# A change to a kernel

A Trainium2 kernel in Tile. Each change is traced through the code before it is run; then its result is given, and at the end why.

## The inputs

From the reference program:

~~~python
D_MODEL = 2048
BATCH = 1
SEQ = 256
DEPTH = 1
CHUNK = 64
POOL_WINDOWS = (2, 4, 8, 16)
POOL_WIDTH = D_MODEL // 2
POOL_GROUP = POOL_WIDTH // len(POOL_WINDOWS)
RET_HEADS = 8
RET_QK_DIM = 128
RET_V_DIM = 256
RET_QK_WIDTH = RET_HEADS * RET_QK_DIM
RET_V_WIDTH = RET_HEADS * RET_V_DIM
D_FF = 5632
CONV_WIDTH = 3
ROPE_BASE = 10000.0
RMS_EPS = 1e-6
GN_EPS = 1e-5
IN_SPLITS = (POOL_WIDTH, RET_QK_WIDTH, RET_QK_WIDTH, RET_V_WIDTH, RET_V_WIDTH, D_MODEL, D_MODEL)
IN_WIDTH = POOL_WIDTH + 2 * RET_QK_WIDTH + 2 * RET_V_WIDTH + 2 * D_MODEL
kernel_name = "hybrid_pool_retention_convglu_block"
_drawn_inputs = setup_inputs
def setup_inputs(seed: int = 0) -> dict:
    key = jax.random.key(seed)
    ks = jax.random.split(key, 16)
    f32 = jnp.float32
    def w(k, shape, fan_in):
        return jax.random.normal(k, shape, f32) * (fan_in ** -0.5)
    def gain(k, shape):
        return 1.0 + 0.02 * jax.random.normal(k, shape, f32)
    return {
        "x": jax.random.normal(ks[0], (BATCH, SEQ, D_MODEL), f32),
        "norm_mix": gain(ks[1], (DEPTH, D_MODEL)),
        "w_in": w(ks[2], (DEPTH, D_MODEL, IN_WIDTH), D_MODEL),
        "w_pool_group": w(ks[3], (DEPTH, len(POOL_WINDOWS), POOL_GROUP, POOL_GROUP), POOL_GROUP),
        "pool_scale": gain(ks[4], (DEPTH, POOL_WIDTH)),
        "w_pool_proj": w(ks[5], (DEPTH, POOL_WIDTH, D_MODEL), POOL_WIDTH),
        "ret_gn_gain": gain(ks[6], (DEPTH, RET_V_WIDTH)),
        "w_ret_proj": w(ks[7], (DEPTH, RET_V_WIDTH, D_MODEL), RET_V_WIDTH),
        "w_out": w(ks[8], (DEPTH, D_MODEL, D_MODEL), D_MODEL),
        "norm_ffn": gain(ks[9], (DEPTH, D_MODEL)),
        "w_up": w(ks[10], (DEPTH, D_MODEL, 2 * D_FF), D_MODEL),
        "conv_w": w(ks[11], (DEPTH, CONV_WIDTH, D_FF), CONV_WIDTH),
        "conv_b": 0.02 * jax.random.normal(ks[12], (DEPTH, D_FF), f32),
        "w_down": w(ks[13], (DEPTH, D_FF, D_MODEL), D_FF),
        "norm_final": gain(ks[14], (D_MODEL,)),
    }
def setup_inputs(seed=0):
    import zlib
    import numpy as np
    out = dict(_drawn_inputs(seed))
    spreads = {}
    factors = {'norm_mix': 3.345,
     'pool_scale': 22.078,
     'ret_gn_gain': 26.801,
     'norm_ffn': 13.707,
     'conv_b': 20.036,
     'norm_final': 7.745}
    for name, (base, spread) in spreads.items():
        noise = np.random.default_rng([zlib.crc32(name.encode()), seed]).standard_normal(out[name].shape)
        drawn = base * np.exp(spread * noise) if base else spread * noise
        out[name] = __import__('jax').numpy.asarray(drawn.astype(out[name].dtype))
    for name, factor in factors.items():
        out[name] = (out[name] * factor).astype(out[name].dtype)
    return out
~~~

## The kernel

This version passes the check below.

~~~python
from collections import deque
from contextlib import ExitStack
import concourse.bass as bass
import concourse.tile as tile
from concourse import mybir
from concourse._compat import with_exitstack
F32 = mybir.dt.float32
F32R = mybir.dt.float32r
BF16 = mybir.dt.bfloat16
I32 = mybir.dt.int32
AF = mybir.ActivationFunctionType
ALU = mybir.AluOpType
PSUM = bass.MemoryType.PSUM
P = 128
D = 2048
T = 256
TB = 2
KT = D // P
NB = 512
HEADS = 8
DV = 256
FF = 5632
NFF = FF // P
CHUNK = 64
WINDOWS = (2, 4, 8, 16)
RMS_EPS = 1e-6
GN_EPS = 1e-5
UNIT = 2048
WARM = 10
C_NFFN = 0
C_GN = 16
C_PSC = 32
C_CONVW = 40
C_CONVB = C_CONVW + 3 * NFF
C_END = C_CONVB + NFF
@with_exitstack
def tile_block(ctx: ExitStack, tc: tile.TileContext, ins, out):
    nc = tc.nc
    pe, act, dve, sp = nc.tensor, nc.scalar, nc.vector, nc.sync
    const = ctx.enter_context(tc.tile_pool(name="const", bufs=1))
    units = ctx.enter_context(tc.tile_pool(name="units", bufs=17))
    wraw = ctx.enter_context(tc.tile_pool(name="wraw", bufs=3))
    wsplit = ctx.enter_context(tc.tile_pool(name="wsplit", bufs=3))
    tmp = ctx.enter_context(tc.tile_pool(name="tmp", bufs=7))
    small = ctx.enter_context(tc.tile_pool(name="small", bufs=2))
    acc = ctx.enter_context(tc.tile_pool(name="acc", bufs=2, space=PSUM))
    aux = ctx.enter_context(tc.tile_pool(name="aux", bufs=4, space=PSUM))
    counter = [0]
    def nm(base):
        counter[0] += 1
        return f"{base}_{counter[0]}"
    def unit(dt=F32):
        return units.tile([P, UNIT], dt, tag="u", name=nm("u"))
    def t2k(n=512, dt=F32):
        return tmp.tile([P, n], dt, tag="t2k", name=nm("t"), padded_shape=[P, 512])
    def acc_pair():
        a = acc.tile([P, 2 * NB], F32, tag="acc", name=nm("acc"))
        return [a[:, i * NB : (i + 1) * NB] for i in range(2)]
    def aux_tile():
        return aux.tile([P, NB], F32, tag="aux", name=nm("aux"))
    def plain(ap):
        return ap.bitcast(F32)
    def split(hi, lo, src):
        act.activation(hi, src, AF.Copy)
        dve.tensor_tensor(lo, src, plain(hi), ALU.subtract)
    def split_scaled(hi, lo, src, scale):
        act.activation(hi, src, AF.Copy, scale=scale)
        dve.scalar_tensor_tensor(lo, src, scale, plain(hi), ALU.mult, ALU.subtract)
    def mm3(o, ah, al, bh, bl, start, stop):
        pe.matmul(o, ah, bh, start=start, stop=False)
        pe.matmul(o, ah, bl, start=False, stop=False)
        pe.matmul(o, al, bh, start=False, stop=stop)
    def load_split(src):
        raw = wraw.tile([P, 2048], F32, tag="raw", name=nm("raw"))
        sp.dma_start(raw, src)
        got = []
        for h in range(2):
            r = raw[:, h * 1024 : (h + 1) * 1024]
            hi = wsplit.tile([P, 1024], F32R, tag="hi", name=nm("hi"))
            lo = wsplit.tile([P, 1024], F32R, tag="lo", name=nm("lo"))
            split(hi, lo, r)
            got.append((hi, lo))
        return got
    def rsqrt(v, n):
        y = small.tile([P, n], F32, tag=f"rs_y{n}", name=nm("y"))
        q = small.tile([P, n], F32, tag=f"rs_q{n}", name=nm("q"))
        yi, vi = y.bitcast(I32), v.bitcast(I32)
        dve.tensor_scalar(yi, vi, 1, None, ALU.logical_shift_right)
        dve.tensor_scalar(yi, yi, -1.0, float(0x5F3759DF), ALU.mult, ALU.add)
        for _ in range(3):
            dve.tensor_tensor(q, y, y, ALU.mult)
            dve.tensor_tensor(q, q, v, ALU.mult)
            dve.tensor_scalar(q, q, -0.5, 1.5, ALU.mult, ALU.add)
            dve.tensor_tensor(y, y, q, ALU.mult)
        return y
    side = deque()
    def tick():
        if side:
            side.popleft()()
    def flush():
        while side:
            side.popleft()()
    front = const.tile([P, KT + T], F32, tag="front", name="front")
    nmix = front[:, :KT]
    xt = [unit() for _ in range(2)]
    NB_P, NB_Q, NB_K, NB_V, NB_GR, NB_SP, NB_SR = 0, 2, 4, 6, 10, 14, 18
    raws = {0: wraw.tile([P, 2048], F32, tag="raw", name=nm("raw"))}
    pieces = ((0, 1), (1, 1)) + tuple((k, 2) for k in range(2, KT, 2))
    def x_piece(k, n):
        return front[:, KT:] if k == 0 else xt[k // 8][:, (k % 8) * T : (k % 8 + n) * T]
    def w_piece(k, n):
        return raws[k // 4][:, k % 4 * NB : (k % 4 + n) * NB]
    def load_x(k, n):
        if k == 0:
            return sp.dma_start(front, ins["xt"][:, : KT + T])
        return sp.dma_start(x_piece(k, n), ins["xt"][:, KT + k * T : KT + (k + n) * T])
    def load_w(k, n, eng):
        return eng.dma_start(w_piece(k, n), ins["w_in"][NB_Q * 4 + k // 4][:, k % 4 * NB : (k % 4 + n) * NB])
    for k, n in pieces[:3]:
        tc.keep_in_program_order(load_x(k, n))
        tc.keep_in_program_order(load_w(k, n, sp if k else act))
    warm = const.tile([P, NB], BF16, tag="warm", name="warm")
    dve.memset(warm, 0.0)
    warm_a = small.tile([P, 1], F32, tag="warm_a", name="warm_a", bufs=1)
    act.activation(warm_a, warm[:, :1], AF.Copy)
    warm_ps = aux_tile()
    for _ in range(WARM):
        pe.matmul(warm_ps, warm[:, :P], warm, start=True, stop=True)
    uh = [unit(F32R) for _ in range(2)]
    ul = [unit(F32R) for _ in range(2)]
    def kview(pair, kt):
        return pair[kt // 8][:, (kt % 8) * T : (kt % 8 + 1) * T]
    first = {}
    for k0, n in pieces:
        g, at = divmod(k0, 4)
        if k0 > 2:
            if at == 0:
                raws[g] = wraw.tile([P, 2048], F32, tag="raw", name=nm("raw"))
            load_x(k0, n)
            load_w(k0, n, sp)
        x2, w2 = x_piece(k0, n), w_piece(k0, n)
        for j in range(n):
            k = k0 + j
            split_scaled(kview(uh, k), kview(ul, k), x2[:, j * T : (j + 1) * T], nmix[:, k : k + 1])
        if at % 2 == 0:
            hi = wsplit.tile([P, 1024], F32R, tag="hi", name=nm("hi"))
            lo = wsplit.tile([P, 1024], F32R, tag="lo", name=nm("lo"))
            first[g, at // 2] = (hi, lo)
        for j in range(n):
            o = slice((at + j) % 2 * NB, ((at + j) % 2 + 1) * NB)
            split(hi[:, o], lo[:, o], w2[:, j * NB : (j + 1) * NB])
    trig = const.tile([P, 2 * TB * 64], F32, tag="trig", name="trig")
    ident = const.tile([P, P], F32, tag="ident", name="ident")
    vecs = const.tile([P, C_END], F32, tag="vecs", name="vecs")
    ssq1 = small.tile([P, TB, 4], F32, tag="ssq1", name="ssq1", bufs=1)
    trig_r = const.tile([P, 2 * TB * 64], F32, tag="trig_r", name="trig_r")
    r1 = []
    def vec(c):
        return vecs[:, c : c + 1]
    ones = const.tile([P, P], F32, tag="ones", name="ones")
    dve.memset(ones, 1.0)
    def rms(ssq):
        v = small.tile([P, TB], F32, tag="rmsv", name=nm("v"))
        dve.tensor_scalar(v, ssq, 1.0 / D, RMS_EPS, ALU.mult, ALU.add)
        return rsqrt(v, TB)
    def x_squares(tb):
        xs = unit()
        sp.dma_start(xs, ins["x"][tb])
        for c in range(4):
            junk = t2k()
            act.activation(junk, xs[:, c * NB : (c + 1) * NB], AF.Square, accum_out=ssq1[:, tb, c : c + 1])
    def x_rms():
        sp.dma_start(trig, ins["trig"])
        sp.dma_start(ident, ins["ident"])
        sp.dma_start(vecs, ins["vecs"])
        ss = small.tile([P, TB], F32, tag="ss", name="ss1")
        dve.tensor_reduce(ss, ssq1, mybir.AxisListType.X, ALU.add)
        r1.append(rms(ss))
        for tb in range(TB):
            t = slice(tb * 128, (tb + 1) * 128)
            dve.tensor_scalar(trig_r[:, t], trig[:, t], r1[0][:, tb : tb + 1], None, ALU.mult)
    def product(src, start, nk, lhs_h, lhs_l, ready=None, bank=None):
        ps = [bank() for _ in range(TB)] if bank else acc_pair()
        for g in range(nk // 4):
            halves = [ready[g, 0], ready[g, 1]] if ready else load_split(src[start + g])
            for hf, (wh, wl) in enumerate(halves):
                for j in range(2):
                    kt = g * 4 + hf * 2 + j
                    s = slice(j * NB, (j + 1) * NB)
                    for tb in range(TB):
                        ah = lhs_h(kt)[:, tb * P : (tb + 1) * P]
                        al = lhs_l(kt)[:, tb * P : (tb + 1) * P]
                        mm3(ps[tb], ah, al, wh[:, s], wl[:, s], kt == 0, kt == nk - 1)
            tick()
        return ps
    def z_block(nb, ready=None, bank=None):
        return product(ins["w_in"], nb * 4, KT, lambda k: kview(uh, k), lambda k: kview(ul, k), ready, bank)
    def rotary_block(nb, qk, base, late=False, ready=None, bank=None):
        def rotate(tb, ps):
            cos = trig_r[:, tb * 128 : tb * 128 + 64].unsqueeze(1).unsqueeze(1).broadcast_to([P, 4, 2, 64])
            sin = trig_r[:, tb * 128 + 64 : tb * 128 + 128].unsqueeze(1).unsqueeze(1).broadcast_to([P, 4, 2, 64])
            v = ps.rearrange("p (h s d) -> p h s d", h=4, s=2)
            a, b, r = t2k(), t2k(), t2k()
            av, bv, rv = (x.rearrange("p (h s d) -> p h s d", h=4, s=2) for x in (a, b, r))
            dve.tensor_tensor(av, v, cos, ALU.mult)
            dve.tensor_tensor(bv, v, sin, ALU.mult)
            dve.tensor_tensor(rv[:, :, 0, :], av[:, :, 0, :], bv[:, :, 1, :], ALU.subtract)
            dve.tensor_tensor(rv[:, :, 1, :], av[:, :, 1, :], bv[:, :, 0, :], ALU.add)
            return r
        def rotate_both():
            rs = [rotate(tb, ps) for tb, ps in enumerate(pss)]
            def turn():
                pts = [aux_tile() for _ in range(TB)]
                for pt, r in zip(pts, rs):
                    for i in range(4):
                        pe.transpose(pt[:, i * P : (i + 1) * P], r[:, i * P : (i + 1) * P], ident)
                for tb, pt in enumerate(pts):
                    dst = [
                        x.rearrange("p (h t) -> p h t", t=T)[:, base : base + 4, tb * P : (tb + 1) * P] for x in qk
                    ]
                    split(dst[0], dst[1], pt.rearrange("p (h t) -> p h t", t=P))
            side.append(turn)
        pss = z_block(nb, ready, bank)
        if late:
            side.append(rotate_both)
        else:
            rotate_both()
    def scaled_split_block(nb, hi, lo, col):
        for tb, ps in enumerate(z_block(nb)):
            s = slice(tb * 1024 + col, tb * 1024 + col + NB)
            split_scaled(hi[:, s], lo[:, s], ps, r1[0][:, tb : tb + 1])
    def gate_block(nb, dst, width, col, func):
        for tb, ps in enumerate(z_block(nb)):
            s = slice(tb * width + col, tb * width + col + NB)
            act.activation(dst[:, s], ps, func, scale=r1[0][:, tb : tb + 1])
    ret_h = [unit(F32R) for _ in range(2)]
    ret_l = [unit(F32R) for _ in range(2)]
    def retention(half, qk, vh, vl):
        dec = unit()
        sp.dma_start(dec[:, : 4 * 384], ins["decay"][:, half * 4 * 384 : (half + 1) * 4 * 384])
        o_all = unit()
        mv = small.tile([P, 8, 2], F32, tag="mv", name=nm("mv"))
        scores = {}
        def score(hd):
            q3 = [x[:, hd * T : (hd + 1) * T] for x in qk]
            k3 = [x[:, (4 + hd) * T : (5 + hd) * T] for x in qk]
            ps = aux_tile()
            mm3(ps[:, :T], k3[0][:, :P], k3[1][:, :P], q3[0], q3[1], True, True)
            mm3(ps[:, T : T + P], k3[0][:, P:], k3[1][:, P:], q3[0][:, P:], q3[1][:, P:], True, True)
            s = t2k(384, F32)
            sh = t2k(384, F32R)
            sl = t2k(384, F32R)
            dve.tensor_tensor(s, ps[:, :384], dec[:, hd * 384 : (hd + 1) * 384], ALU.mult)
            split(sh, sl, s)
            scores[hd] = (sh, sl)
        def output(hd):
            sh, sl = scores.pop(hd)
            po = aux_tile()
            v0 = slice(hd * DV, (hd + 1) * DV)
            v1 = slice(1024 + hd * DV, 1024 + (hd + 1) * DV)
            mm3(po[:, :DV], sh[:, :P], sl[:, :P], vh[:, v0], vl[:, v0], True, True)
            mm3(po[:, DV:], sh[:, P : 2 * P], sl[:, P : 2 * P], vh[:, v0], vl[:, v0], True, False)
            mm3(po[:, DV:], sh[:, 2 * P :], sl[:, 2 * P :], vh[:, v1], vl[:, v1], False, True)
            for tb in range(TB):
                st = small.tile([P, 6], F32, tag="st", name=nm("st"))
                dve.bn_stats(st, po[:, tb * DV : (tb + 1) * DV])
                dve.bn_aggr(mv[:, hd * 2 + tb, :], st)
            ov = o_all.rearrange("p (b h e) -> p b h e", b=TB, h=4)
            act.activation(ov[:, :, hd, :], po.rearrange("p (b e) -> p b e", b=TB), AF.Copy)
        side.append(lambda: score(0))
        for hd in range(1, 4):
            side.append(lambda hd=hd: (score(hd), output(hd - 1)))
        side.append(lambda: output(3))
        return o_all, mv
    def group_norm(half, o_all, mv, sg):
        got = []
        def scale():
            var = small.tile([P, 8], F32, tag="var", name=nm("var"))
            dve.tensor_scalar(var, mv[:, :, 1], GN_EPS, None, ALU.add)
            got.append(rsqrt(var, 8))
        def apply(hd):
            rg = got[0]
            for tb in range(TB):
                i = hd * 2 + tb
                s = slice(tb * 1024 + hd * DV, tb * 1024 + (hd + 1) * DV)
                dve.tensor_scalar(o_all[:, s], o_all[:, s], mv[:, i, 0:1], rg[:, i : i + 1], ALU.subtract, ALU.mult)
                dve.tensor_tensor(o_all[:, s], o_all[:, s], sg[:, s], ALU.mult)
        def turn(heads):
            pts = [aux_tile() for _ in heads]
            for pt, hd in zip(pts, heads):
                for c in range(2):
                    for tb in range(TB):
                        ct = hd * 2 + c
                        pe.transpose(
                            pt[:, c * T + tb * P : c * T + (tb + 1) * P],
                            o_all[:, tb * 1024 + ct * P : tb * 1024 + (ct + 1) * P],
                            ident,
                        )
            for pt, hd in zip(pts, heads):
                for c in range(2):
                    ct = half * 8 + hd * 2 + c
                    split_scaled(kview(ret_h, ct), kview(ret_l, ct), pt[:, c * T : (c + 1) * T], vec(C_GN + ct))
        side.append(lambda: (scale(), apply(0)))
        side.append(lambda: apply(1))
        side.append(lambda: apply(2))
        side.append(lambda: (turn((0, 1)), apply(3)))
        side.append(lambda: None)
        side.append(lambda: turn((2, 3)))
    for _ in range(KT // 4 + 2):
        side.append(lambda: None)
    side.append(lambda: x_squares(0))
    side.append(lambda: x_squares(1))
    side.append(x_rms)
    for half in range(2):
        qk = [unit(F32R), unit(F32R)]
        if half == 0:
            rotary_block(NB_Q, qk, 0, late=True, ready=first, bank=aux_tile)
            rotary_block(NB_K, qk, 4, late=True)
        else:
            rotary_block(NB_Q + half, qk, 0)
            rotary_block(NB_K + half, qk, 4)
        vh, vl = unit(F32R), unit(F32R)
        for c in range(2):
            scaled_split_block(NB_V + 2 * half + c, vh, vl, c * NB)
        flush()
        o_all, mv = retention(half, qk, vh, vl)
        sg = unit()
        for c in range(2):
            gate_block(NB_GR + 2 * half + c, sg, 1024, c * NB, AF.Silu)
        flush()
        group_norm(half, o_all, mv, sg)
    ph, pl = unit(F32R), unit(F32R)
    for c in range(2):
        scaled_split_block(NB_P + c, ph, pl, c * NB)
    flush()
    cnt = const.tile([P, 4, 16], F32, tag="cnt", name="cnt")
    sp.dma_start(cnt, ins["invcnt"])
    pm_raw = wraw.tile([P, 2048], F32, tag="raw", name="pm_raw")
    sp.dma_start(pm_raw[:, : 4 * 384], ins["poolmat"])
    pm = unit(F32R)
    act.activation(pm[:, : 4 * 384], pm_raw[:, : 4 * 384], AF.Copy)
    wg_raw = wraw.tile([P, 2048], F32, tag="raw", name="wg_raw")
    sp.dma_start(wg_raw, ins["w_pool_group"])
    wg_h, wg_l = unit(F32R), unit(F32R)
    split(wg_h, wg_l, wg_raw)
    mix_h, mix_l = unit(F32R), unit(F32R)
    pooled = {}
    def pool(g):
        m0 = pm[:, g * 384 : g * 384 + T]
        m1 = pm[:, g * 384 + T : (g + 1) * 384]
        ps = aux_tile()
        for c in range(2):
            ct = g * 2 + c
            for x in (ph, pl):
                pe.matmul(
                    ps[:, c * T : (c + 1) * T], x[:, ct * P : (ct + 1) * P], m0, start=x is ph, stop=False
                )
            for x in (ph, pl):
                pe.matmul(
                    ps[:, c * T + P : (c + 1) * T],
                    x[:, 1024 + ct * P : 1024 + (ct + 1) * P],
                    m1,
                    start=False,
                    stop=x is pl,
                )
        s = t2k()
        sv, pv = (x.rearrange("p (c t) -> p c t", c=2) for x in (s, ps))
        dve.tensor_scalar(s, ps, 1.0 / WINDOWS[g], None, ALU.mult)
        dve.tensor_tensor(sv[:, :, :16], pv[:, :, :16], cnt[:, g : g + 1, :].broadcast_to([P, 2, 16]), ALU.mult)
        pooled[g] = (t2k(512, F32R), t2k(512, F32R))
        split(pooled[g][0], pooled[g][1], s)
    def mix(g):
        xh, xl = pooled.pop(g)
        ps = aux_tile()
        for m in range(2):
            for k in range(2):
                w = slice((g * 2 + k) * T + m * P, (g * 2 + k) * T + (m + 1) * P)
                x = slice(k * T, (k + 1) * T)
                mm3(ps[:, m * T : (m + 1) * T], wg_h[:, w], wg_l[:, w], xh[:, x], xl[:, x], k == 0, k == 1)
        for m in range(2):
            dt = g * 2 + m
            split_scaled(
                mix_h[:, dt * T : (dt + 1) * T],
                mix_l[:, dt * T : (dt + 1) * T],
                ps[:, m * T : (m + 1) * T],
                vec(C_PSC + dt),
            )
    side.append(lambda: pool(0))
    for g in range(1, 4):
        side.append(lambda g=g: (pool(g), mix(g - 1)))
    side.append(lambda: mix(3))
    sgp = [unit(), unit()]
    sgr = [unit(), unit()]
    for base, dst in ((NB_SP, sgp), (NB_SR, sgr)):
        for nb in range(4):
            gate_block(base + nb, dst[nb // 2], 1024, (nb % 2) * NB, AF.Sigmoid)
    flush()
    mg_h = [unit(F32R) for _ in range(2)]
    mg_l = [unit(F32R) for _ in range(2)]
    for nb in range(4):
        psp = product(
            ins["w_pool_proj"],
            nb * 2,
            8,
            lambda k: mix_h[:, k * T : (k + 1) * T],
            lambda k: mix_l[:, k * T : (k + 1) * T],
        )
        cols = [slice(tb * 1024 + (nb % 2) * NB, tb * 1024 + (nb % 2 + 1) * NB) for tb in range(TB)]
        gated = [t2k() for _ in range(TB)]
        for tb in range(TB):
            dve.tensor_tensor(gated[tb], psp[tb], sgp[nb // 2][:, cols[tb]], ALU.mult)
        psr = product(ins["w_ret_proj"], nb * 4, KT, lambda k: kview(ret_h, k), lambda k: kview(ret_l, k))
        for tb in range(TB):
            a, b = gated[tb], t2k()
            dve.tensor_tensor(b, psr[tb], sgr[nb // 2][:, cols[tb]], ALU.mult)
            dve.tensor_tensor(a, a, b, ALU.add)
        def turn(merged=gated, nb=nb):
            pts = [aux_tile() for _ in range(TB)]
            for pt, a in zip(pts, merged):
                for c in range(4):
                    pe.transpose(pt[:, c * P : (c + 1) * P], a[:, c * P : (c + 1) * P], ident)
            n0 = (nb % 2) * 4
            for tb, pt in enumerate(pts):
                dst = [
                    x[nb // 2].rearrange("p (k t) -> p k t", t=T)[:, n0 : n0 + 4, tb * P : (tb + 1) * P]
                    for x in (mg_h, mg_l)
                ]
                split(dst[0], dst[1], pt.rearrange("p (c t) -> p c t", t=P))
        side.append(turn)
    ht = [unit(F32R) for _ in range(4)]
    def hview(kt):
        return ht[kt // 4][:, (kt % 4) * 2 * T : (kt % 4 + 1) * 2 * T]
    ssq2 = small.tile([P, TB, 4], F32, tag="ssq2", name="ssq2", bufs=1)
    h = [unit() for _ in range(TB)]
    for tb in range(TB):
        sp.dma_start(h[tb], ins["x"][tb])
    def h_squares(nb):
        for tb in range(TB):
            junk = t2k()
            s = slice(nb * NB, (nb + 1) * NB)
            act.activation(junk, h[tb][:, s], AF.Square, accum_out=ssq2[:, tb, nb : nb + 1])
    def turn_h(nb):
        pts = [aux_tile() for _ in range(2)]
        for c in range(4):
            ct = nb * 4 + c
            for tb in range(TB):
                o = c % 2 * T + tb * P
                pe.transpose(pts[c // 2][:, o : o + P], h[tb][:, ct * P : (ct + 1) * P], ident)
        for c in range(4):
            ct = nb * 4 + c
            o = slice(c % 2 * T, (c % 2 + 1) * T)
            split_scaled(hview(ct)[:, :T], hview(ct)[:, T:], pts[c // 2][:, o], vec(C_NFFN + ct))
    for nb in range(4):
        ps = product(ins["w_out"], nb * 4, KT, lambda k: kview(mg_h, k), lambda k: kview(mg_l, k))
        s = slice(nb * NB, (nb + 1) * NB)
        for tb in range(TB):
            dve.tensor_tensor(h[tb][:, s], ps[tb], h[tb][:, s], ALU.add)
        side.append(lambda nb=nb: turn_h(nb))
        side.append(lambda nb=nb: h_squares(nb))
    rb = const.tile([P, T], F32, tag="rb", name="rb")
    def norm2():
        ss = small.tile([P, TB], F32, tag="ss", name="ss")
        dve.tensor_reduce(ss, ssq2, mybir.AxisListType.X, ALU.add)
        r2 = rms(ss)
        pb = aux_tile()
        for tb in range(TB):
            dg = tmp.tile([P, P], F32, tag="dg", name=nm("dg"), bufs=1)
            dve.tensor_scalar(dg, ident, r2[:, tb : tb + 1], None, ALU.mult)
            pe.matmul(pb[:, tb * P : (tb + 1) * P], ones, dg, start=True, stop=True)
        dve.tensor_copy(rb, pb[:, :T])
    side.append(norm2)
    ah = [unit(F32R) for _ in range((NFF + 7) // 8)]
    al = [unit(F32R) for _ in range((NFF + 7) // 8)]
    for j in range(NFF):
        o = acc_pair()
        w2 = [load_split(ins["w_up"][2 * j + half]) for half in range(2)]
        def wide(half, hf):
            for i in range(8):
                kt = hf * 8 + i
                pe.matmul(o[half], w2[half][hf][0][:, i * P : (i + 1) * P], hview(kt), start=kt == 0, stop=False)
                if i % 4 == 3:
                    tick()
        def narrow(half, hf):
            for i in range(8):
                kt = hf * 8 + i
                wl = w2[half][hf][1][:, i * P : (i + 1) * P]
                pe.matmul(o[half][:, :T], wl, hview(kt)[:, :T], start=False, stop=kt == KT - 1)
        if j == 0:
            for hf in range(2):
                for part in (wide, narrow):
                    for half in range(2):
                        part(half, hf)
        else:
            for half in range(2):
                for part in (wide, narrow):
                    for hf in range(2):
                        part(half, hf)
        small_part, gu = t2k(), t2k()
        for half in range(2):
            act.activation(small_part[:, half * T : (half + 1) * T], o[half][:, T:], AF.Copy)
        for half in range(2):
            h2 = slice(half * T, (half + 1) * T)
            dve.tensor_tensor(gu[:, h2], o[half][:, :T], small_part[:, h2], ALU.add)
        gv = gu.rearrange("p (s t) -> p s t", s=2)
        dve.tensor_tensor(gv, gv, rb.unsqueeze(1).broadcast_to([P, 2, T]), ALU.mult)
        g, u = gu[:, :T], gu[:, T:]
        c = t2k(T)
        w = [vec(C_CONVW + i * NFF + j) for i in range(3)]
        dve.tensor_scalar(c, g, w[2], None, ALU.mult)
        dve.scalar_tensor_tensor(c[:, 1:], g[:, : T - 1], w[1], c[:, 1:], ALU.mult, ALU.add)
        dve.scalar_tensor_tensor(c[:, 2:], g[:, : T - 2], w[0], c[:, 2:], ALU.mult, ALU.add)
        act.activation(c, c, AF.Silu, bias=vec(C_CONVB + j))
        dve.tensor_tensor(c, c, u, ALU.mult)
        s = slice((j % 8) * T, (j % 8 + 1) * T)
        split(ah[j // 8][:, s], al[j // 8][:, s], c)
    gf = unit()
    sp.dma_start(gf, ins["norm_final"].broadcast_to([P, D]))
    ssq3 = small.tile([P, TB, 5], F32, tag="ssq3", name="ssq3", bufs=1)
    part = small.tile([P, TB], F32, tag="part", name="part", bufs=1)
    def residual(tb, nb, ps):
        n = NB // 2 if nb == 3 else NB
        g = t2k() if nb == 3 else h[tb][:, nb * NB : (nb + 1) * NB]
        a = None
        for c in range(0, NB, n):
            s = slice(nb * NB + c, nb * NB + c + n)
            dve.tensor_tensor(h[tb][:, s], ps[:, c : c + n], h[tb][:, s], ALU.add)
            junk = t2k()
            i = nb + c // n
            act.activation(junk[:, :n], h[tb][:, s], AF.Square, accum_out=ssq3[:, tb, i : i + 1])
        for c in range(0, NB, n):
            s = slice(nb * NB + c, nb * NB + c + n)
            if c:
                a = small.tile([P, 1], F32, tag="fin0", name=nm("fin"))
                dve.tensor_scalar(a, ssq3[:, tb, 3:4], 1.0 / D, part[:, tb : tb + 1], ALU.mult, ALU.add)
            dve.tensor_tensor(g[:, c : c + n], h[tb][:, s], gf[:, s], ALU.mult)
        return g, a
    def finish(tb, last, a):
        v, y, q = (small.tile([P, 1], F32, tag=f"fin{i}", name=nm("fin")) for i in range(1, 4))
        act.activation(y, ssq3[:, tb, 4:5], AF.Sqrt, scale=1.0 / D, bias=a)
        dve.tensor_scalar(v, ssq3[:, tb, 4:5], 1.0 / D, a, ALU.mult, ALU.add)
        r = small.tile([P, 1], F32, tag="fin_r", name=nm("r"))
        dve.reciprocal(y, y)
        dve.tensor_scalar(q, y, y, v, ALU.mult, ALU.mult)
        dve.tensor_scalar(q, q, -0.5, 1.5, ALU.mult, ALU.add)
        dve.tensor_tensor(r, y, q, ALU.mult)
        for nb in range(4):
            s = slice(nb * NB, (nb + 1) * NB)
            g = last if nb == 3 else h[tb][:, s]
            o = t2k()
            if nb:
                dve.tensor_scalar(o, g, r, None, ALU.mult)
            else:
                act.activation(o, g, AF.Copy, scale=r)
            (sp if nb else act).dma_start(out[tb * P : (tb + 1) * P, s], o)
    for nb in range(3):
        ps = product(ins["w_down"], nb * 11, NFF, lambda k: kview(ah, k), lambda k: kview(al, k))
        for tb in range(TB):
            residual(tb, nb, ps[tb])
    for tb in range(TB):
        dve.tensor_reduce(part[:, tb : tb + 1], ssq3[:, tb, :3], mybir.AxisListType.X, ALU.add)
    dve.tensor_scalar(part, part, 1.0 / D, RMS_EPS, ALU.mult, ALU.add)
    act.activation(warm_a, part[:, :1], AF.Sqrt)
    LAST = 8
    ps = [acc_pair()[0] for _ in range(TB)]
    held = []
    for g in range(NFF // 4):
        if g * 4 >= NFF - LAST and g == NFF // 4 - 1:
            raw = wraw.tile([P, 2048], F32, tag="raw", name=nm("raw"))
            sp.dma_start(raw, ins["w_down"][33 + g])
            hi, lo = unit(F32R), unit(F32R)
            halves = []
            for h2 in range(2):
                s = slice(h2 * 1024, (h2 + 1) * 1024)
                split(hi[:, s], lo[:, s], raw[:, s])
                halves.append((hi[:, s], lo[:, s]))
        else:
            halves = load_split(ins["w_down"][33 + g])
        for hf, (wh, wl) in enumerate(halves):
            for j in range(2):
                kt = g * 4 + hf * 2 + j
                s = slice(j * NB, (j + 1) * NB)
                def mm(tb, kt=kt, wh=wh[:, s], wl=wl[:, s]):
                    t = slice(tb * P, (tb + 1) * P)
                    mm3(ps[tb], kview(ah, kt)[:, t], kview(al, kt)[:, t], wh, wl, kt == 0, kt == NFF - 1)
                mm(0)
                if kt < NFF - LAST:
                    mm(1)
                else:
                    held.append(mm)
    finish(0, *residual(0, 3, ps[0]))
    for mm in held:
        mm(1)
    finish(1, *residual(1, 3, ps[1]))
def _blocks(w, np):
    k, n = w.shape
    a = w.reshape(k // 512, 4, P, n // NB, NB).transpose(3, 0, 2, 1, 4)
    return np.ascontiguousarray(a).reshape(-1, P, 4 * NB)
def _columns(v):
    return v.reshape(-1, P).T
def _arrays(np, x, norm_mix, w_in, w_pool_group, pool_scale, w_pool_proj, ret_gn_gain,
            w_ret_proj, w_out, norm_ffn, w_up, conv_w, conv_b, w_down, norm_final):
    f = np.float32
    a = {}
    x = np.asarray(x)[0]
    xt = np.ascontiguousarray(x.T.reshape(KT, P, T).transpose(1, 0, 2)).reshape(P, KT * T)
    a["xt"] = np.concatenate([_columns(np.asarray(norm_mix)[0]), xt], axis=1)
    a["x"] = x.reshape(TB, P, D)
    a["w_in"] = _blocks(np.asarray(w_in)[0], np)
    a["w_pool_proj"] = _blocks(np.asarray(w_pool_proj)[0], np)
    a["w_ret_proj"] = _blocks(np.asarray(w_ret_proj)[0], np)
    a["w_out"] = _blocks(np.asarray(w_out)[0], np)
    a["w_down"] = _blocks(np.asarray(w_down)[0], np)
    up = np.asarray(w_up)[0].reshape(KT, P, 2, NFF, P).transpose(3, 2, 1, 0, 4)
    a["w_up"] = np.ascontiguousarray(up).reshape(2 * NFF, P, KT * P)
    g = np.asarray(w_pool_group)[0].reshape(4, 2, P, 256).transpose(2, 0, 1, 3)
    a["w_pool_group"] = np.ascontiguousarray(g).reshape(P, 2048)
    cw = np.asarray(conv_w)[0].reshape(3, NFF, P).transpose(2, 0, 1).reshape(P, 3 * NFF)
    a["vecs"] = np.concatenate(
        [
            _columns(np.asarray(norm_ffn)[0]),
            _columns(np.asarray(ret_gn_gain)[0]),
            _columns(np.asarray(pool_scale)[0]),
            cw,
            _columns(np.asarray(conv_b)[0]),
        ],
        axis=1,
    )
    a["norm_final"] = np.asarray(norm_final).reshape(1, D)
    t = np.arange(T)
    inv = 10000.0 ** (-np.arange(64) / 64.0)
    ang = t[:, None].astype(f) * inv.astype(f)[None, :]
    ang = ang.astype(np.float64)
    trig = np.stack([np.cos(ang), np.sin(ang)], axis=1).astype(f)
    a["trig"] = np.ascontiguousarray(trig.reshape(TB, P, 128).transpose(1, 0, 2)).reshape(P, 2 * TB * 64)
    log_g = np.log(1.0 - 2.0 ** (-5.0 - np.arange(HEADS)))
    j, i = t[:, None], t[None, :]
    gap = np.where(j // CHUNK <= i // CHUNK, np.abs(i - j), np.inf)
    dec = np.exp(gap[None] * log_g[:, None, None]) * 128.0**-0.5
    dec = np.concatenate([dec[:, :P, :], dec[:, P:, P:]], axis=2).astype(f)
    a["decay"] = np.ascontiguousarray(dec.transpose(1, 0, 2)).reshape(P, HEADS * 384)
    cnt = np.stack([np.minimum(t + 1, w) for w in WINDOWS])
    cnt = (1.0 / cnt[:, :16]).astype(f).reshape(1, 4, 16)
    a["invcnt"] = np.ascontiguousarray(np.broadcast_to(cnt, (P, 4, 16)))
    win = np.stack([((j <= i) & (j > i - w)).astype(f) - np.minimum(i + 1, w) * (i == j) for w in WINDOWS])
    win = np.concatenate([win[:, :P, :], win[:, P:, P:]], axis=2).astype(f)
    a["poolmat"] = np.ascontiguousarray(win.transpose(1, 0, 2)).reshape(P, 4 * 384)
    a["ident"] = np.eye(P, dtype=f)
    return a
def kernel(**inputs):
    import numpy as np
    import concourse.bacc as bacc
    from concourse.bass_utils import run_bass_kernel_spmd
    arrays = _arrays(np, **inputs)
    nc = bacc.Bacc("TRN2", target_bir_lowering=False, num_devices=1)
    feed, ins = {}, {}
    for name, a in arrays.items():
        a = np.ascontiguousarray(a)
        feed[f"in_{name}"] = a
        ins[name] = nc.dram_tensor(f"in_{name}", a.shape, mybir.dt.from_np(a.dtype), kind="ExternalInput").ap()
    out = nc.dram_tensor("out_0", (T, D), F32, kind="ExternalOutput").ap()
    with tile.TileContext(nc) as tc:
        tile_block(tc, ins, out)
    r = run_bass_kernel_spmd(nc, [feed], core_ids=[0])
    return r.results[0]["out_0"].reshape(1, T, D)
~~~

## The check

Each version is built for the chip and then run in the instruction-level simulator with its race detector on. The run must end, and the outputs must be finite and agree with the reference within bounds. A version can fail by a data race, a semaphore race, a deadlock, NaN or inf, wrong values, a read of memory that it has not written, or a refusal by the build. The simulator fills memory that was never written with NaN and refuses most reads of bytes that still belong to an earlier tile. Tile gives a tile its slot at its first write; tiles of one tag take their slots in the order in which the code first writes them, while other ready work may be reordered; a deadlock over slots is found when the kernel is built.

## Change 1, to the kernel above

~~~diff
--- before.py
+++ after.py
@@ -27,6 +27,7 @@
 GN_EPS = 1e-5
 UNIT = 2048
 WARM = 10
+STRASSEN = (1, 4, 7, 10, 13, 16)
 C_NFFN = 0
 C_GN = 16
 C_PSC = 32
@@ -38,12 +39,12 @@
     nc = tc.nc
     pe, act, dve, sp = nc.tensor, nc.scalar, nc.vector, nc.sync
     const = ctx.enter_context(tc.tile_pool(name="const", bufs=1))
-    units = ctx.enter_context(tc.tile_pool(name="units", bufs=17))
+    units = ctx.enter_context(tc.tile_pool(name="units", bufs=18))
     wraw = ctx.enter_context(tc.tile_pool(name="wraw", bufs=3))
-    wsplit = ctx.enter_context(tc.tile_pool(name="wsplit", bufs=3))
+    wsplit = ctx.enter_context(tc.tile_pool(name="wsplit", bufs=4))
     tmp = ctx.enter_context(tc.tile_pool(name="tmp", bufs=7))
     small = ctx.enter_context(tc.tile_pool(name="small", bufs=2))
-    acc = ctx.enter_context(tc.tile_pool(name="acc", bufs=2, space=PSUM))
+    acc = ctx.enter_context(tc.tile_pool(name="acc", bufs=4, space=PSUM))
     aux = ctx.enter_context(tc.tile_pool(name="aux", bufs=4, space=PSUM))
     counter = [0]
     def nm(base):
@@ -53,9 +54,8 @@
         return units.tile([P, UNIT], dt, tag="u", name=nm("u"))
     def t2k(n=512, dt=F32):
         return tmp.tile([P, n], dt, tag="t2k", name=nm("t"), padded_shape=[P, 512])
-    def acc_pair():
-        a = acc.tile([P, 2 * NB], F32, tag="acc", name=nm("acc"))
-        return [a[:, i * NB : (i + 1) * NB] for i in range(2)]
+    def acc_tile():
+        return acc.tile([P, NB], F32, tag="acc", name=nm("acc"))
     def aux_tile():
         return aux.tile([P, NB], F32, tag="aux", name=nm("aux"))
     def plain(ap):
@@ -119,7 +119,7 @@
     for k, n in pieces[:3]:
         tc.keep_in_program_order(load_x(k, n))
         tc.keep_in_program_order(load_w(k, n, sp if k else act))
-    warm = const.tile([P, NB], BF16, tag="warm", name="warm")
+    warm = tmp.tile([P, NB], BF16, tag="t2k", name="warm", padded_shape=[P, 1024])
     dve.memset(warm, 0.0)
     warm_a = small.tile([P, 1], F32, tag="warm_a", name="warm_a", bufs=1)
     act.activation(warm_a, warm[:, :1], AF.Copy)
@@ -180,7 +180,7 @@
             t = slice(tb * 128, (tb + 1) * 128)
             dve.tensor_scalar(trig_r[:, t], trig[:, t], r1[0][:, tb : tb + 1], None, ALU.mult)
     def product(src, start, nk, lhs_h, lhs_l, ready=None, bank=None):
-        ps = [bank() for _ in range(TB)] if bank else acc_pair()
+        ps = [(bank or acc_tile)() for _ in range(TB)]
         for g in range(nk // 4):
             halves = [ready[g, 0], ready[g, 1]] if ready else load_split(src[start + g])
             for hf, (wh, wl) in enumerate(halves):
@@ -468,11 +468,28 @@
             dve.tensor_scalar(dg, ident, r2[:, tb : tb + 1], None, ALU.mult)
             pe.matmul(pb[:, tb * P : (tb + 1) * P], ones, dg, start=True, stop=True)
         dve.tensor_copy(rb, pb[:, :T])
+    h_out = [tc.dram_tile([P, D], F32, name=f"h_out{tb}") for tb in range(TB)]
+    def put_away():
+        for tb in range(TB):
+            sp.dma_start(h_out[tb], h[tb])
     side.append(norm2)
-    ah = [unit(F32R) for _ in range((NFF + 7) // 8)]
-    al = [unit(F32R) for _ in range((NFF + 7) // 8)]
+    side.append(put_away)
+    plain_h = [unit(F32R) for _ in range(4)]
+    plain_l = [unit(F32R) for _ in range(4)]
+    sums_h = [unit(F32R) for _ in range(3)]
+    sums_l = [unit(F32R) for _ in range(3)]
+    plain_groups = [g for g in range(NFF // 2) if g not in STRASSEN]
+    def plain_a(g, k, t):
+        n = plain_groups.index(g) * 2 + k
+        o = n % 8 * T
+        return [x[n // 8][:, o + t.start : o + t.stop] for x in (plain_h, plain_l)]
+    def sums_a(g, c):
+        n = STRASSEN.index(g)
+        o = n % 2 * 7 * P
+        return [x[n // 2][:, o + c.start : o + c.stop] for x in (sums_h, sums_l)]
+    cs = None
     for j in range(NFF):
-        o = acc_pair()
+        o = [acc_tile() for _ in range(2)]
         w2 = [load_split(ins["w_up"][2 * j + half]) for half in range(2)]
         def wide(half, hf):
             for i in range(8):
@@ -510,16 +527,35 @@
         dve.scalar_tensor_tensor(c[:, 1:], g[:, : T - 1], w[1], c[:, 1:], ALU.mult, ALU.add)
         dve.scalar_tensor_tensor(c[:, 2:], g[:, : T - 2], w[0], c[:, 2:], ALU.mult, ALU.add)
         act.activation(c, c, AF.Silu, bias=vec(C_CONVB + j))
-        dve.tensor_tensor(c, c, u, ALU.mult)
-        s = slice((j % 8) * T, (j % 8 + 1) * T)
-        split(ah[j // 8][:, s], al[j // 8][:, s], c)
-    gf = unit()
-    sp.dma_start(gf, ins["norm_final"].broadcast_to([P, D]))
+        grp, odd = divmod(j, 2)
+        if grp not in STRASSEN:
+            dve.tensor_tensor(c, c, u, ALU.mult)
+            split(*plain_a(grp, odd, slice(0, T)), c)
+        elif not odd:
+            cs = t2k()
+            dve.tensor_tensor(cs[:, P : 2 * P], c[:, :P], u[:, :P], ALU.mult)
+            dve.tensor_tensor(cs[:, :P], c[:, P:], u[:, P:], ALU.mult)
+        else:
+            dve.tensor_tensor(cs[:, 2 * P :], c, u, ALU.mult)
+            a21, a11, a12, a22 = (cs[:, i * P : (i + 1) * P] for i in range(4))
+            st = t2k()
+            s1, s2, s3, s4 = (st[:, i * P : (i + 1) * P] for i in range(4))
+            split(*sums_a(grp, slice(0, 3 * P)), cs[:, P:])
+            dve.tensor_tensor(s1, a21, a22, ALU.add)
+            dve.tensor_tensor(s2, s1, a11, ALU.subtract)
+            dve.tensor_tensor(s3, a11, a21, ALU.subtract)
+            dve.tensor_tensor(s4, a12, s2, ALU.subtract)
+            split(*sums_a(grp, slice(3 * P, 7 * P)), st)
+    h = [unit() for _ in range(TB)]
+    for tb in range(TB):
+        sp.dma_start(h[tb], h_out[tb])
     ssq3 = small.tile([P, TB, 5], F32, tag="ssq3", name="ssq3", bufs=1)
     part = small.tile([P, TB], F32, tag="part", name="part", bufs=1)
     def residual(tb, nb, ps):
         n = NB // 2 if nb == 3 else NB
         g = t2k() if nb == 3 else h[tb][:, nb * NB : (nb + 1) * NB]
+        gf = t2k()
+        sp.dma_start(gf, ins["norm_final"][:, nb * NB : (nb + 1) * NB].broadcast_to([P, NB]))
         a = None
         for c in range(0, NB, n):
             s = slice(nb * NB + c, nb * NB + c + n)
@@ -532,7 +568,11 @@
             if c:
                 a = small.tile([P, 1], F32, tag="fin0", name=nm("fin"))
                 dve.tensor_scalar(a, ssq3[:, tb, 3:4], 1.0 / D, part[:, tb : tb + 1], ALU.mult, ALU.add)
-            dve.tensor_tensor(g[:, c : c + n], h[tb][:, s], gf[:, s], ALU.mult)
+            dve.tensor_tensor(g[:, c : c + n], h[tb][:, s], gf[:, c : c + n], ALU.mult)
+        if nb == 2:
+            pt = part[:, tb : tb + 1]
+            dve.tensor_reduce(pt, ssq3[:, tb, :3], mybir.AxisListType.X, ALU.add)
+            dve.tensor_scalar(pt, pt, 1.0 / D, RMS_EPS, ALU.mult, ALU.add)
         return g, a
     def finish(tb, last, a):
         v, y, q = (small.tile([P, 1], F32, tag=f"fin{i}", name=nm("fin")) for i in range(1, 4))
@@ -552,45 +592,104 @@
             else:
                 act.activation(o, g, AF.Copy, scale=r)
             (sp if nb else act).dma_start(out[tb * P : (tb + 1) * P, s], o)
-    for nb in range(3):
-        ps = product(ins["w_down"], nb * 11, NFF, lambda k: kview(ah, k), lambda k: kview(al, k))
-        for tb in range(TB):
-            residual(tb, nb, ps[tb])
+    NG = NFF // 2
+    TAIL = 2
+    def pair(p, final_banks, sum_banks):
+        p2, p3, p4, c22 = final_banks
+        p1, p5, p6, p7 = sum_banks
+        first_of = {id(x): None for x in (*final_banks, *sum_banks)}
+        def mm(o, a, b, last=False):
+            start = first_of.pop(id(o), 0) is None
+            mm3(o, *a, *b, start, last)
+        def load(g):
+            raw = wraw.tile([P, 2048], F32, tag="raw", name=nm("raw"))
+            sp.dma_start(raw, ins["w_down"][p * NG + g])
+            return raw
+        def pieces(src):
+            hi = wsplit.tile([P, 1024], F32R, tag="hi", name=nm("hi"))
+            lo = wsplit.tile([P, 1024], F32R, tag="lo", name=nm("lo"))
+            split(hi, lo, src)
+            return [(hi[:, i * NB : (i + 1) * NB], lo[:, i * NB : (i + 1) * NB]) for i in range(2)]
+        def strassen(g, last):
+            raw = load(g)
+            b21, b11, b12, b22 = (raw[:, i * NB : (i + 1) * NB] for i in range(4))
+            t13 = unit()[:, : 2 * NB]
+            dve.tensor_tensor(t13, raw[:, 2 * NB :], raw[:, NB : 3 * NB], ALU.subtract)
+            q21, q11 = pieces(raw[:, : 2 * NB])
+            dve.tensor_tensor(b12, b22, t13[:, :NB], ALU.subtract)
+            q2, q22 = pieces(raw[:, 2 * NB :])
+            both = unit(F32R)
+            split(both[:, : 2 * NB], both[:, 2 * NB :], t13)
+            q1, q3 = ((both[:, i * NB : (i + 1) * NB], both[:, (2 + i) * NB : (3 + i) * NB]) for i in range(2))
+            dve.tensor_tensor(b21, b21, b12, ALU.subtract)
+            four = wsplit.tile([P, 1024], F32R, tag="hi", name=nm("four"))
+            q4 = (four[:, :NB], four[:, NB:])
+            split(*q4, b21)
+            a = [sums_a(g, slice(i * P, (i + 1) * P)) for i in range(7)]
+            a11, a12, a22, s1, s2, s3, s4 = a
+            mm(p1, a11, q11, last)
+            mm(p2, a12, q21)
+            mm(p6, s2, q2, last)
+            mm(p3, s4, q22)
+            mm(p7, s3, q3, last)
+            mm(p5, s1, q1, last)
+            mm(p4, a22, q4)
+        def plain(g, halves, tb, half, last):
+            o = ((p2, p3), (p4, c22))[tb][half]
+            t = slice(tb * P, (tb + 1) * P)
+            for i, k in enumerate((1, 0) if half == 0 else (0, 1)):
+                mm(o, plain_a(g, k, t), halves[half][i], last and i == 1)
+        held = []
+        for g in range(NG):
+            if g in STRASSEN:
+                strassen(g, g == STRASSEN[-1])
+                if g == STRASSEN[-1]:
+                    left, right = (slice((2 * p + i) * NB, (2 * p + i + 1) * NB) for i in range(2))
+                    u1, u2, u3 = t2k(), t2k(), t2k()
+                    act.activation(u1, p1, AF.Copy)
+                    dve.tensor_tensor(u2, p6, u1, ALU.add)
+                    dve.tensor_tensor(u3, p7, u2, ALU.add)
+                    dve.tensor_tensor(h[0][:, right], p5, h[0][:, right], ALU.add)
+                    dve.tensor_tensor(h[1][:, right], p5, h[1][:, right], ALU.add)
+                    dve.tensor_tensor(h[0][:, left], u1, h[0][:, left], ALU.add)
+                    dve.tensor_tensor(h[0][:, right], u2, h[0][:, right], ALU.add)
+                    dve.tensor_tensor(h[1][:, left], u3, h[1][:, left], ALU.add)
+                    dve.tensor_tensor(h[1][:, right], u3, h[1][:, right], ALU.add)
+                continue
+            if p == 1 and g == NG - 1:
+                raw = load(g)
+                hi, lo = unit(F32R), unit(F32R)
+                for i in range(2):
+                    s = slice(i * 1024, (i + 1) * 1024)
+                    split(hi[:, s], lo[:, s], raw[:, s])
+                q = [(hi[:, i * NB : (i + 1) * NB], lo[:, i * NB : (i + 1) * NB]) for i in range(4)]
+                halves = [q[:2], q[2:]]
+            else:
+                raw = load(g)
+                halves = [pieces(raw[:, i * 1024 : (i + 1) * 1024]) for i in range(2)]
+            wait = p == 1 and g >= NG - TAIL
+            for half in range(2):
+                for tb in range(TB):
+                    run = lambda g=g, halves=halves, tb=tb, half=half: plain(g, halves, tb, half, g == NG - 1)
+                    if wait and tb:
+                        held.append((half, run))
+                    else:
+                        run()
+        return sorted(held, key=lambda x: x[0])
+    final = [acc_tile() for _ in range(4)]
+    pair(0, final, [aux_tile() for _ in range(4)])
     for tb in range(TB):
-        dve.tensor_reduce(part[:, tb : tb + 1], ssq3[:, tb, :3], mybir.AxisListType.X, ALU.add)
-    dve.tensor_scalar(part, part, 1.0 / D, RMS_EPS, ALU.mult, ALU.add)
-    act.activation(warm_a, part[:, :1], AF.Sqrt)
-    LAST = 8
-    ps = [acc_pair()[0] for _ in range(TB)]
-    held = []
-    for g in range(NFF // 4):
-        if g * 4 >= NFF - LAST and g == NFF // 4 - 1:
-            raw = wraw.tile([P, 2048], F32, tag="raw", name=nm("raw"))
-            sp.dma_start(raw, ins["w_down"][33 + g])
-            hi, lo = unit(F32R), unit(F32R)
-            halves = []
-            for h2 in range(2):
-                s = slice(h2 * 1024, (h2 + 1) * 1024)
-                split(hi[:, s], lo[:, s], raw[:, s])
-                halves.append((hi[:, s], lo[:, s]))
-        else:
-            halves = load_split(ins["w_down"][33 + g])
-        for hf, (wh, wl) in enumerate(halves):
-            for j in range(2):
-                kt = g * 4 + hf * 2 + j
-                s = slice(j * NB, (j + 1) * NB)
-                def mm(tb, kt=kt, wh=wh[:, s], wl=wl[:, s]):
-                    t = slice(tb * P, (tb + 1) * P)
-                    mm3(ps[tb], kview(ah, kt)[:, t], kview(al, kt)[:, t], wh, wl, kt == 0, kt == NFF - 1)
-                mm(0)
-                if kt < NFF - LAST:
-                    mm(1)
-                else:
-                    held.append(mm)
-    finish(0, *residual(0, 3, ps[0]))
-    for mm in held:
-        mm(1)
-    finish(1, *residual(1, 3, ps[1]))
+        for i in range(2):
+            residual(tb, i, final[tb * 2 + i])
+    act.activation(warm_a, ssq3[:, 1, 1:2], AF.Sqrt)
+    final = [aux_tile() for _ in range(4)]
+    held = pair(1, final, [acc_tile() for _ in range(4)])
+    residual(0, 2, final[0])
+    finish(0, *residual(0, 3, final[1]))
+    for half, run in held:
+        run()
+    residual(1, 2, final[2])
+    finish(1, *residual(1, 3, final[3]))
 def _blocks(w, np):
     k, n = w.shape
     a = w.reshape(k // 512, 4, P, n // NB, NB).transpose(3, 0, 2, 1, 4)
@@ -609,7 +708,9 @@
     a["w_pool_proj"] = _blocks(np.asarray(w_pool_proj)[0], np)
     a["w_ret_proj"] = _blocks(np.asarray(w_ret_proj)[0], np)
     a["w_out"] = _blocks(np.asarray(w_out)[0], np)
-    a["w_down"] = _blocks(np.asarray(w_down)[0], np)
+    dn = np.asarray(w_down)[0].reshape(NFF // 2, 2, P, 2, 2, NB)
+    dn = np.stack([dn[:, 1, :, :, 0], dn[:, 0, :, :, 0], dn[:, 0, :, :, 1], dn[:, 1, :, :, 1]], axis=3)
+    a["w_down"] = np.ascontiguousarray(dn.transpose(2, 0, 1, 3, 4)).reshape(NFF, P, 4 * NB)
     up = np.asarray(w_up)[0].reshape(KT, P, 2, NFF, P).transpose(3, 2, 1, 0, 4)
     a["w_up"] = np.ascontiguousarray(up).reshape(2 * NFF, P, KT * P)
     g = np.asarray(w_pool_group)[0].reshape(4, 2, P, 256).transpose(2, 0, 1, 3)
@@ -651,7 +752,7 @@
     import concourse.bacc as bacc
     from concourse.bass_utils import run_bass_kernel_spmd
     arrays = _arrays(np, **inputs)
-    nc = bacc.Bacc("TRN2", target_bir_lowering=False, num_devices=1)
+    nc = bacc.Bacc("TRN2", target_bir_lowering=False, num_devices=1, dynamic_dma_scratch_size=2048)
     feed, ins = {}, {}
     for name, a in arrays.items():
         a = np.ascontiguousarray(a)
~~~

### Trace

**Step 1. The diff, hunk by hunk.**
- `STRASSEN = (1, 4, 7, 10, 13, 16)`: new constant.
- Pools: units 17→18, `wsplit` 3→4, `acc` from 2 two-bank tiles to 4 one-bank tiles.
- `warm` moves from `const` into a `t2k` slot.
- `product` takes `(bank or acc_tile)()`.
- `h_out` DRAM tiles and `put_away`; `ah`/`al` become `plain_*` (8 units) and `sums_*` (6 units).
- The up loop's tail writes `cs`, `st` and the sums.
- `h` is reloaded, `gf` becomes a piece per residual, and `part` is made at `nb == 2`.
- The down projection becomes `pair(p, ...)` with seven products per Strassen group.
- The host `w_down` layout changes, as does `dynamic_dma_scratch_size=2048`.

**Step 2. Does SBUF hold it?** Bytes per partition:
- units 18·8192 = 147456
- `wraw` 24576
- `wsplit` 2 tags·4·4096 = 32768
- `t2k` 7·2048 = 14336, `dg` 512
- const: 1088+1024+512+864+1024+512+256+1024 = 6304
- `small`, each slot padded to 32 B: `warm_a` 32, `ssq1` 32, the four rsqrt tags 256, `rmsv` 64, `ss` 64, `mv` 128, `st` 64, `var` 64, `ssq2` 32, `ssq3` 64, `part` 32, `fin0..3` 256, `fin_r` 64 = 1152

The sum is 227104. The Trainium skill's SBUF page gives 224 KiB active less the descriptor scratch. If the new argument is bytes per partition, the limit is at most 229376 − 2048 = 227328, so at most 224 bytes remain. The old version sums to 211744 against about 212,800 with 16 KiB scratch, which agrees with that reading. No DMA is issued from GpSimd, so the smaller ring has no user. It fits narrowly; how the builder treats the argument is not printed.

**Step 3. PSUM.** `acc` 4 banks plus `aux` 4 banks is 8, the full count, as before. `warm` is `[P, 512]` BF16 padded to 2048 B, equal to the other `t2k` slots, and `dve.memset(warm, 0.0)` precedes its readers.

**Step 4. Unit slots through the FFN.** When the up loop begins, `ht` holds 3 of its 4 and `h` 2. The queue then holds `turn_h(3)`, `h_squares(3)`, `norm2`, `put_away`. At `j == 0`, `wide(0,0)` ticks twice and `wide(1,0)` twice, so all four are issued before the first `plain_h` write. `rb` is therefore written before `rb.unsqueeze(1)` reads it. `put_away` closes over the name `h`, which is rebound later; it runs at j = 0, before `h = [unit() for _ in range(TB)]`, so it stores the right tiles. Peak: `ht` 4 + plain 8 + sums 6 = 18. After j = 43 `ht` is released and the new `h` takes 2: 16 live, 2 free.

**Step 5. Do those 2 free units suffice?** `strassen` takes `t13` and `both`, exactly 2. The next group's `t13` waits only for earlier reads and matmuls. At p = 1, g = 21, `hi` and `lo` take two; the last Strassen group is 16, whose two are released by its own reads and matmuls. No cycle appears.

**Step 6. Indices.** There are 22 groups, 6 Strassen and 16 plain. Plain n runs 0..31, `n // 8` 0..3, last end 2048. Sums n runs 0..5, unit 0..2, last end 1792. For g = 1: j = 2 puts tokens 128..255 into `cs[:, :P]` (A21) and tokens 0..127 into `cs[:, P:2P]` (A11); j = 3 writes A12 and A22. All 512 columns are written before `split(*sums_a(grp, slice(0, 3 * P)), cs[:, P:])`. `st` has all four quarters written before its split. `cs` and the next trip's four temporaries make 5 of 7 slots.

**Step 7. Weight layout.** `reshape(22, 2, P, 2, 2, NB)` is (g, k, row, p, half, col), and column p·1024 + half·512 covers 2048. The stack yields B21, B11, B12, B22; the transpose gives index p·22 + g, matching `ins["w_down"][p * NG + g]`.

**Step 8. Algebra.** `t13` = [B12−B11, B22−B12] = [T1, T3]. `b12` becomes B22−T1 = T2 after `t13` has read the old B12, and nothing needs the old value later. `b21` becomes B21−T2 = −T4 after `pieces` has copied B21. Is the sign of p4 wrong? C21 = U3 − A22·T4, and p4 accumulates A22·(−T4), so adding it is correct. The other outputs:
- h[0] left receives P1 and p2.
- h[0] right receives P5+U2 and p3 = S4·B22.
- h[1] left receives U3 and p4.
- h[1] right receives P5+U3 and c22.

These are the Winograd identities. Each `dve.tensor_tensor` there has at most one PSUM input; u1 and u2 are in SBUF.

**Step 9. Plain groups.** For half 0 the pieces are [B21, B11] with k order (1, 0); for half 1, [B12, B22] with (0, 1). The bank choice `((p2, p3), (p4, c22))[tb][half]` agrees with `final[tb * 2 + i]`.

**Step 10. Start flags.** `first_of.pop(id(o), 0) is None` is true once per bank and 0 afterwards. Lists and locals keep the objects alive, so ids do not repeat. Each bank has one open accumulation group, so `first_mm` clearing a whole bank, per the Trainium skill's PSUM page, clears nobody else's bits. The final `last` comes at g = 16 for sums and g = 21 for finals; sorting `held` by half keeps 20 before 21.

**Step 11. Bank turnover.** At p = 1 the finals need the aux banks that pair 0 used for sums. Those are read at g = 16 of pair 0. The new acc sums are first written at g = 1, after `residual(tb, i, ...)` has drained all four old finals. PE's wait is met by DVE work already issued.

**Step 12. `wsplit`.** A Strassen group writes 3 `hi` and 2 `lo` tiles, below 4. Held g = 20 pins 2 of each; g = 21 uses units, so the held work blocks nothing.

**Step 13. Tail.** `ssq3[:, tb, :3]` is complete when `nb == 2` runs: columns 0, 1 come from pair 0, column 2 from the current call. `part` precedes the nb = 3 call. `gf[:, c : c + n]` is local, covering 0..511. `warm_a` reads `ssq3[:, 1, 1:2]`, written by `residual(1, 1)`. An nb = 3 call and `finish` use `gf`, two junks, `g`, then four `o`, and all except `g` retire promptly.

**Step 14. DRAM round trip.** `h_out` is stored and later loaded on the same queue. The skill's DMA page says queue order does not order them, so a completion wait is needed; these are Tile's own DRAM tiles, whose accesses are tracked, and the load's read after the store gets that wait. The body of `tc.dram_tile` is not printed.

**Step 15. Weighing.** No fault is found. The riskiest new access is the load `sp.dma_start(h[tb], h_out[tb])`, closed by the tracked write in `sp.dma_start(h_out[tb], h[tb])`. The narrowest margin is at most 224 bytes of SBUF, and a build refusal there is the remaining risk. The forecast is a pass.

Verdict before the run: it passes the check (chance of passing: 84 in 100).

### Result

The version passed the check. It also gave the right result on a Trainium2 chip.

## Why change 1 passed

A near version deadlocked:

~~~text
DeadlockException: Deadlock detected!
Tile u_1645_10150 (needed by I-10151, InstActivation from kernel.py::64) is waiting for a slot of tag 'u' of pool 'units' (bufs=17); all of that tag's slots are held by u_1624_10089, u_1625_10090, u_1640_10139, u_928_5537, u_929_5538, u_930_5539, u_931_5540, u_932_5541, u_933_5542, u_934_5543, u_935_5544, u_936_5545, u_937_5546, u_938_5547, u_939_5548, u_940_5549, u_941_5550.
Tile raw_1675_10355 (needed by I-10356, InstDMACopy from kernel.py::606) is waiting for a slot of tag 'raw' of pool 'wraw' (bufs=3); all of that tag's slots are held by raw_1657_10246, raw_1665_10287, raw_1670_10321.
[cut]
~~~

From that version to this one:

~~~diff
--- before.py
+++ after.py
@@ -40,5 +40,5 @@
     pe, act, dve, sp = nc.tensor, nc.scalar, nc.vector, nc.sync
     const = ctx.enter_context(tc.tile_pool(name="const", bufs=1))
-    units = ctx.enter_context(tc.tile_pool(name="units", bufs=17))
+    units = ctx.enter_context(tc.tile_pool(name="units", bufs=18))
     wraw = ctx.enter_context(tc.tile_pool(name="wraw", bufs=3))
     wsplit = ctx.enter_context(tc.tile_pool(name="wsplit", bufs=4))
@@ -120,5 +120,5 @@
         tc.keep_in_program_order(load_x(k, n))
         tc.keep_in_program_order(load_w(k, n, sp if k else act))
-    warm = const.tile([P, NB], BF16, tag="warm", name="warm")
+    warm = tmp.tile([P, NB], BF16, tag="t2k", name="warm", padded_shape=[P, 1024])
     dve.memset(warm, 0.0)
     warm_a = small.tile([P, 1], F32, tag="warm_a", name="warm_a", bufs=1)
~~~

The deciding place is the `units` pool in `strassen`. After the up loop, `plain_h`, `plain_l`, `sums_h` and `sums_l` hold 4+4+3+3 = 14 units and the reloaded `h` holds 2. Each group then takes `t13 = unit()[:, : 2 * NB]` and `both = unit(F32R)`. The activation inside `split(both[:, : 2 * NB], both[:, 2 * NB :], t13)` reads `t13` while writing `both`, so both must be live: 18 slots, exactly `bufs=18`.

With `bufs=17` the message shows this count: fourteen holders `u_928`..`u_941`, `u_1624` and `u_1625` (`h`), and `u_1640`. Counting `nm` calls makes `u_1640` the first group's `t13` and `u_1645`, wanted by InstActivation I-10151, its `both`. `t13` is freed only after that activation, which cannot start. The full `raw` tag is likely a consequence.

The rule is Tile's slot rule as the message states it, with lifetimes from the code: a tile waits while live tiles hold every slot of its tag.

Space pays for the eighteenth unit: 227104 bytes per partition by recount. With `warm` still in `const` it would be 228128, above 227328 if `dynamic_dma_scratch_size=2048` is bytes per partition; no run of that combination is shown.

The other risks close too: one open accumulation group per bank, and the sign of `p4`.

The trace in hindsight. Steps 4 and 5 decided it: 16 live units plus "exactly 2" is the 18 that the near version's message confirms. The recount gives 227104 bytes, 16 plain and 6 Strassen groups, and 1792 as the end of the last sums slice. Step 2 guessed the scratch argument's unit; the pass settles that the build accepts the space, though not the exact limit. Step 14 rested on the unprinted `tc.dram_tile`; the run settles that the store and reload are ordered for the checker, and the chip run gave the right values. Step 5 did not spell out that `t13` and `both` must coexist inside one instruction.

To carry over. When a change makes a helper take pool tiles while long-lived tiles fill the same tag, add the long-lived tiles to all tiles that a single instruction reads and writes, and compare that sum with `bufs`. When a slot is added, add the space up again in bytes.
